# Causal masking of diagonal score blocks in the stick-breaking layer: order and accumulation of the TensorE matmuls

A Trainium2 kernel in raw Bass, reviewed for correctness before it was run.

## The reference

~~~python
import math
import jax, jax.numpy as jnp
from jax import lax
import numpy as np
D_MODEL = 1024
BATCH = 1
SEQ = 1024
DEPTH = 2
DEC_BATCH = 1
DEC_SEQ = 32
PAST_LEN = 512
CHUNK = 64
QBLK = 128
PLE_DIM = 256
ROPE_THETA = 500000.0
EPS = 1e-6
NEG_INF = -1e30
A_HEADS = 8
A_DH = 64
A_WIDTH = A_HEADS * 2 * A_DH
A_ROT = A_DH // 4
B_HEADS = 16
B_DH = 64
B_WIDTH = B_HEADS * B_DH
N_A = (DEPTH + 1) // 2
N_B = DEPTH // 2
kernel_name = 'hybrid_diffattn_stickbreak_stream_step'
def _rmsnorm(x, g):
    xf = x.astype(jnp.float32)
    y = xf * lax.rsqrt(jnp.mean(xf * xf, axis=-1, keepdims=True) + EPS)
    return (y * g.astype(jnp.float32)).astype(x.dtype)
def _rope(x, pos):
    half = A_ROT // 2
    inv = ROPE_THETA ** (-jnp.arange(half, dtype=jnp.float32) * 2.0 / A_ROT)
    ang = pos.astype(jnp.float32)[:, None] * inv[None, :]
    shape = (1, x.shape[1]) + (1,) * (x.ndim - 3) + (half,)
    c = jnp.cos(ang).reshape(shape)
    s = jnp.sin(ang).reshape(shape)
    xf = x.astype(jnp.float32)
    x1 = xf[..., :half]
    x2 = xf[..., half:A_ROT]
    out = jnp.concatenate([x1 * c - x2 * s, x2 * c + x1 * s, xf[..., A_ROT:]], axis=-1)
    return out.astype(x.dtype)
def _sweep(block_fn, q, q_pos):
    b, t = q.shape[:2]
    if t <= QBLK:
        return block_fn(q, q_pos)
    nb = t // QBLK
    qb = jnp.moveaxis(q.reshape((b, nb, QBLK) + q.shape[2:]), 1, 0)
    pb = q_pos.reshape(nb, QBLK)
    ob = lax.map(lambda a: block_fn(a[0], a[1]), (qb, pb))
    return jnp.moveaxis(ob, 0, 1).reshape((b, t) + ob.shape[3:])
def _with_past(new, past, pos):
    if past is None:
        return new, pos
    k_pos = jnp.concatenate([jnp.arange(past.shape[1], dtype=jnp.int32), pos])
    return jnp.concatenate([past.astype(new.dtype), new], axis=1), k_pos
def _diff_attn(h, pos, w_in, lq1, lk1, lq2, lk2, sub_g, w_out, lam_init, k_past, v_past):
    b, t, _ = h.shape
    q, k, v, g = jnp.split(h @ w_in, 4, axis=-1)
    q = _rope(q.reshape(b, t, A_HEADS, 2, A_DH), pos)
    k = _rope(k.reshape(b, t, A_HEADS, 2, A_DH), pos)
    v = v.reshape(b, t, A_HEADS, 2 * A_DH)
    k_all, k_pos = _with_past(k, k_past, pos)
    v_all, _ = _with_past(v, v_past, pos)
    f32 = jnp.float32
    lam = (jnp.exp(jnp.sum(lq1.astype(f32) * lk1.astype(f32)))
           - jnp.exp(jnp.sum(lq2.astype(f32) * lk2.astype(f32))) + lam_init)
    kf = k_all.astype(f32)
    vf = v_all.astype(f32)
    k_chunk = k_pos // CHUNK
    def block(qb, qpb):
        s = jnp.einsum('bqhcd,bkhcd->bhcqk', qb.astype(f32), kf) * (A_DH ** -0.5)
        mask = k_chunk[None, :] <= (qpb // CHUNK)[:, None]
        pr = jax.nn.softmax(jnp.where(mask, s, NEG_INF), axis=-1)
        w = pr[:, :, 0] - lam * pr[:, :, 1]
        return jnp.einsum('bhqk,bkhe->bqhe', w, vf)
    o = _sweep(block, q, pos)
    o = _rmsnorm(o, sub_g) * (1.0 - lam_init)
    o = o.reshape(b, t, A_WIDTH).astype(h.dtype) * jax.nn.silu(g)
    return o @ w_out, k, v
def _stick_breaking(h, pos, w_in, w_out, k_past, v_past):
    b, t, _ = h.shape
    q, k, v, g = jnp.split(h @ w_in, 4, axis=-1)
    q = q.reshape(b, t, B_HEADS, B_DH)
    k = k.reshape(b, t, B_HEADS, B_DH)
    v = v.reshape(b, t, B_HEADS, B_DH)
    k_all, k_pos = _with_past(k, k_past, pos)
    v_all, _ = _with_past(v, v_past, pos)
    f32 = jnp.float32
    kf = k_all.astype(f32)
    vf = v_all.astype(f32)
    def block(qb, qpb):
        z = jnp.einsum('bqhd,bkhd->bhqk', qb.astype(f32), kf) * (B_DH ** -0.5)
        valid = k_pos[None, :] < qpb[:, None]
        log_keep = jnp.where(valid, jax.nn.log_sigmoid(-z), 0.0)
        after = lax.cumsum(log_keep, axis=3, reverse=True) - log_keep
        a = jnp.where(valid, jnp.exp(jax.nn.log_sigmoid(z) + after), 0.0)
        return jnp.einsum('bhqk,bkhd->bqhd', a, vf)
    o = _sweep(block, q, pos)
    o = o.reshape(b, t, B_WIDTH).astype(h.dtype) * jax.nn.silu(g)
    return o @ w_out, k, v
def _trunk(x, p, pos, a_norm_g, a_w_in, a_lam_q1, a_lam_k1, a_lam_q2, a_lam_k2, a_subln_g, a_w_out,
           b_norm_g, b_w_in, b_w_out, ple_w_proj, ple_w_gate, final_norm_g,
           a_k_past, a_v_past, b_k_past, b_v_past):
    ak, av, bk, bv = [], [], [], []
    for i in range(DEPTH):
        j = i // 2
        if i % 2 == 0:
            lam_init = 0.8 - 0.6 * math.exp(-0.3 * i)
            y, k, v = _diff_attn(_rmsnorm(x, a_norm_g[j]), pos, a_w_in[j], a_lam_q1[j], a_lam_k1[j],
                                 a_lam_q2[j], a_lam_k2[j], a_subln_g[j], a_w_out[j], lam_init,
                                 None if a_k_past is None else a_k_past[j],
                                 None if a_v_past is None else a_v_past[j])
            ak.append(k)
            av.append(v)
        else:
            y, k, v = _stick_breaking(_rmsnorm(x, b_norm_g[j]), pos, b_w_in[j], b_w_out[j],
                                      None if b_k_past is None else b_k_past[j],
                                      None if b_v_past is None else b_v_past[j])
            bk.append(k)
            bv.append(v)
        x = x + y
        x = x + jax.nn.sigmoid(x @ ple_w_gate[i]) * (p[i] @ ple_w_proj[i])
    return _rmsnorm(x, final_norm_g), jnp.stack(ak), jnp.stack(av), jnp.stack(bk), jnp.stack(bv)
def setup_inputs(seed: int = 0) -> dict:
    key = jax.random.key(seed)
    ks = jax.random.split(key, 24)
    f32 = jnp.float32
    def nrm(k, shape, scale=1.0):
        return jax.random.normal(k, shape, f32) * scale
    return {
        'x_prompt': nrm(ks[0], (BATCH, SEQ, D_MODEL)),
        'x_sample': nrm(ks[1], (DEC_BATCH, DEC_SEQ, D_MODEL)),
        'cache_a_k': nrm(ks[2], (N_A, DEC_BATCH, PAST_LEN, A_HEADS, 2, A_DH)),
        'cache_a_v': nrm(ks[3], (N_A, DEC_BATCH, PAST_LEN, A_HEADS, 2 * A_DH)),
        'cache_b_k': nrm(ks[4], (N_B, DEC_BATCH, PAST_LEN, B_HEADS, B_DH)),
        'cache_b_v': nrm(ks[5], (N_B, DEC_BATCH, PAST_LEN, B_HEADS, B_DH)),
        'p_prompt': nrm(ks[6], (DEPTH, BATCH, SEQ, PLE_DIM)),
        'p_sample': nrm(ks[7], (DEPTH, DEC_BATCH, DEC_SEQ, PLE_DIM)),
        'a_norm_g': 1.0 + nrm(ks[8], (N_A, D_MODEL), 0.02),
        'a_w_in': nrm(ks[9], (N_A, D_MODEL, 4 * A_WIDTH), D_MODEL ** -0.5),
        'a_lam_q1': nrm(ks[10], (N_A, A_DH), 0.1),
        'a_lam_k1': nrm(ks[11], (N_A, A_DH), 0.1),
        'a_lam_q2': nrm(ks[12], (N_A, A_DH), 0.1),
        'a_lam_k2': nrm(ks[13], (N_A, A_DH), 0.1),
        'a_subln_g': 1.0 + nrm(ks[14], (N_A, 2 * A_DH), 0.02),
        'a_w_out': nrm(ks[15], (N_A, A_WIDTH, D_MODEL), A_WIDTH ** -0.5),
        'b_norm_g': 1.0 + nrm(ks[16], (N_B, D_MODEL), 0.02),
        'b_w_in': nrm(ks[17], (N_B, D_MODEL, 4 * B_WIDTH), D_MODEL ** -0.5),
        'b_w_out': nrm(ks[18], (N_B, B_WIDTH, D_MODEL), B_WIDTH ** -0.5),
        'ple_w_proj': nrm(ks[19], (DEPTH, PLE_DIM, D_MODEL), PLE_DIM ** -0.5),
        'ple_w_gate': nrm(ks[20], (DEPTH, D_MODEL, D_MODEL), D_MODEL ** -0.5),
        'final_norm_g': 1.0 + nrm(ks[21], (D_MODEL,), 0.02),
    }
def reference(x_prompt, x_sample, cache_a_k, cache_a_v, cache_b_k, cache_b_v, p_prompt, p_sample,
              a_norm_g, a_w_in, a_lam_q1, a_lam_k1, a_lam_q2, a_lam_k2, a_subln_g, a_w_out,
              b_norm_g, b_w_in, b_w_out, ple_w_proj, ple_w_gate, final_norm_g):
    pos_p = jnp.arange(x_prompt.shape[1], dtype=jnp.int32)
    pos_s = cache_a_k.shape[2] + jnp.arange(x_sample.shape[1], dtype=jnp.int32)
    y_prompt, ak_p, av_p, bk_p, bv_p = _trunk(
        x_prompt, p_prompt, pos_p, a_norm_g, a_w_in, a_lam_q1, a_lam_k1, a_lam_q2, a_lam_k2,
        a_subln_g, a_w_out, b_norm_g, b_w_in, b_w_out, ple_w_proj, ple_w_gate, final_norm_g,
        None, None, None, None)
    y_sample, ak_s, av_s, bk_s, bv_s = _trunk(
        x_sample, p_sample, pos_s, a_norm_g, a_w_in, a_lam_q1, a_lam_k1, a_lam_q2, a_lam_k2,
        a_subln_g, a_w_out, b_norm_g, b_w_in, b_w_out, ple_w_proj, ple_w_gate, final_norm_g,
        cache_a_k, cache_a_v, cache_b_k, cache_b_v)
    return (y_prompt, y_sample, ak_p, av_p, bk_p, bv_p, ak_s, av_s, bk_s, bv_s)
_drawn_inputs = setup_inputs
def setup_inputs(seed=0):
    import zlib
    import numpy as np
    out = dict(_drawn_inputs(seed))
    spreads = {}
    factors = {'a_norm_g': 2.985,
     'a_lam_q1': 8.0,
     'a_subln_g': 7.198,
     'b_norm_g': 8.066,
     'final_norm_g': 7.545,
     'cache_a_v': 2.882,
     'cache_b_k': 2.742,
     'a_lam_q2': 3.006}
    for name, (base, spread) in spreads.items():
        noise = np.random.default_rng([zlib.crc32(name.encode()), seed]).standard_normal(out[name].shape)
        drawn = base * np.exp(spread * noise) if base else spread * noise
        out[name] = __import__('jax').numpy.asarray(drawn.astype(out[name].dtype))
    for name, factor in factors.items():
        out[name] = (out[name] * factor).astype(out[name].dtype)
    return out
~~~

## The kernel before

This version passed the check below.

Parts that the change does not touch are left out, as marked.

~~~python
import math
from contextlib import ExitStack
import numpy as np
import concourse.bass as bass
from concourse import mybir
F32 = mybir.dt.float32
F32R = mybir.dt.float32r
ACT = mybir.ActivationFunctionType
ALU = mybir.AluOpType
AX = mybir.AxisListType
P = 128
D = 1024
KT = D // P
SEQ, DEC, PAST = 1024, 32, 512
ROWS = SEQ + DEC
NT = SEQ // P
PADDED = SEQ + P
GROUPS = D // P
DH = 64
STAGES = 4
PB = PAST // P
PLE = 256
PT = PLE // P
CHUNK = 64
EPS = 1e-6
QC = 512
NEG = -1e30
SOFT_MAX = 40.0
TURN_BANKS = 3
CHUNKS = [(0, QC), (QC, QC), (SEQ, DEC)]
GC = ROWS // 3
GATES = [(c * GC, GC) for c in range(3)]
GATED = (2, 3, 3)
TILES = [(t, P) for t in range(NT)] + [(NT, DEC)]
PIECES = [(0, 3 * P), (3 * P, 3 * P), (6 * P, 2 * P + DEC)]
STAGE = 2 * D
LOADED = GROUPS - 1
AREA = 2 * 3 * D
HEADS = 2
CREDIT = 1
# ... lines 41 to 52 left out
def semaphores(nc, ctx, name, per):
    made = {x: nc.alloc_semaphore(f"{name}_{x}") for x in per}
# ... lines 55 to 59 left out
    return made
def start_credits(eng, S, part=0, parts=1):
    for sem in list(S.values())[part::parts]:
        eng.sem_inc(sem, CREDIT)
# ... lines 64 to 78 left out
def lift_phase(nc, top, x_in, norm_gain, ident, h, tables, lams, sub_gain, neg_lam, gain, first_weights, stage, area):
    lam_init = 0.8 - 0.6 * math.exp(-0.3 * 0)
    SLOTS = 4
    with ExitStack() as ctx:
        sb = lambda n, s, dt=F32: ctx.enter_context(nc.sbuf_tensor(f"lift_{n}", s, dt))
# ... lines 84 to 86 left out
        ps = ctx.enter_context(nc.psum_tensor("lift_ps", [P, SLOTS, KT, P], F32))
        names = ["lams", "lam_step", "lam_exp", "tables", "ident", "norm_gain", "sum", "log", "rstd", "h", "turned",
                 "high", "low", "staged", "w_high", "fill"] + [f"x{s}" for s in range(SLOTS)]
        S = {x: nc.alloc_semaphore(f"lift_{x}") for x in names}
# ... lines 91 to 115 left out
        def _(act):
            act.dma_start(ident[0][:, :], ident[1]).then_inc(S["ident"], 16)
            for n, row in enumerate(lams):
                act.dma_start(rows[:, n, :], row.to_broadcast([P, DH])).then_inc(S["lams"], 16)
            act.dma_start(gain[:, :], sub_gain.rearrange("o p -> p o")).then_inc(S["lams"], 16)
            act.preload_act_table_set("natural_log_exp_and_others")
# ... lines 122 to 192 left out
def diff_layer(nc, top, name, h, w_in, k_past, v_past, k_out, v_out, o_dram, w_out, ident, neg_lam, gain, cos, sin, stage, area, pj):
    NQ = 3 * P
    UNITS = [(qb * P, P, (qb + 1) * P) for qb in range(NT)] + [(SEQ, DEC, PAST + DEC)]
    AHEAD = 2
    LAST = 13
    GATE_AT = {9: 0, 10: 1, 11: 2}
    PAST_AT = 6
    WEIGHTS_AT = {9: range(0, 3), 10: range(3, 6), 11: range(6, KT)}
    GATE_WEIGHTS_AT = {12: 0, 13: 1}
    BLOCKS_AT = {12: range(0, 2), 13: range(2, 4)}
    OUT_AT = {9: 0, 10: 1}
    VALUES_AFTER = (4, 8)
# ... lines 205 to 210 left out
    with ExitStack() as ctx:
        sb = lambda n, s, dt=F32: ctx.enter_context(nc.sbuf_tensor(f"{name}_{n}", s, dt))
        pb = lambda n, s: ctx.enter_context(nc.psum_tensor(f"{name}_{n}", s, F32))
# ... lines 214 to 235 left out
        S = semaphores(nc, ctx, name, table)
# ... lines 237 to 651 left out
        def _(pe):
# ... lines 653 to 671 left out
            EARLY, LATE = range(0, 5), range(5, KT)
# ... lines 673 to 678 left out
            def body(r, more):
# ... lines 680 to 743 left out
                def variance(c):
# ... lines 745 to 748 left out
                    elif c == 1:
                        pe.wait_ge(S["moved"], at.all("moved"))
                    pe.matmul(var_bank(c)[:, 0:cn], mean[:, :], squares(c), start=True, stop=True).then_inc(S["var"], 1)
                def gate_project(c, ks):
                    if ks[0] == 0:
# ... lines 754 to 827 left out
def stick_layer(nc, top, name, h, w_in, k_past, v_past, k_out, v_out, o_dram, w_out, ident, masks, stage, norm, area, pj):
    NQ = 3 * P
    PAIRS = [(0, b) for b in range(4)] + [(1, 0), (2, 0)] + [(1, b) for b in range(1, 8)]
    UNITS = [(c, b, hd) for c, b in PAIRS for hd in range(1 if c == 2 else 2)]
    NP, N, SPLIT = len(PAIRS), len(UNITS), len(UNITS) - 1
    SAMPLE = PAIRS.index((2, 0))
    CARRIED = sum(c < 2 and b > 0 for c, b in PAIRS)
    SB = PB + 1
    SN = SB * DEC
    AHEAD = 6
    GATE_AT = {3: 0, 4: 1, 5: 2}
    TILE_AT = {0: 6, 1: 7, 2: 8, 8: 1, 9: 2, 10: 3, 11: 4}
    WEIGHTS_AT = {3: range(0, 4), 5: range(4, KT)}
    GATE_WEIGHTS_AT = {8: 0, 9: 1}
    BLOCKS_AT = {6 + k: k for k in range(LOADED)}
    OUT_AT = {3: 0, 5: 1}
    STORED = (0, 2, 1)
# ... lines 845 to 850 left out
    values_of = lambda t: PAIRS.index((1, t)) + 1
    def span(c, b):
        q = max(0, b * P - c * QC)
        return q, QC - q, b >= 4 * c
    with ExitStack() as ctx:
        sb = lambda n, s, dt=F32: ctx.enter_context(nc.sbuf_tensor(f"{name}_{n}", s, dt))
        pb = lambda n, s: ctx.enter_context(nc.psum_tensor(f"{name}_{n}", s, F32))
# ... lines 858 to 882 left out
        S = semaphores(nc, ctx, name, table)
# ... lines 884 to 893 left out
        by_token = lambda t, part: norm["token"][0:TILES[t][1], part, t:t + 1]
        def bank(s):
            return sc[:, 2 * (pair(s) % 2) + UNITS[s][2], :]
        def views(s):
            c, b, hd = UNITS[s]
            if c == 2:
# ... lines 900 to 985 left out
        def _(act):
# ... lines 987 to 1002 left out
            def body(r, more):
# ... lines 1004 to 1047 left out
                for i in range(NP + 1):
# ... lines 1049 to 1069 left out
                    if more and i in GATE_WEIGHTS_AT:
                        act.wait_ge(S["g_ready"], at.all("g_ready"))
                        split_gate(r + 1, GATE_WEIGHTS_AT[i])
                    if not more and i in OUT_AT:
                        n = OUT_AT[i]
                        act.wait_ge(S["pj_tok"], at.all("pj_tok"))
                        act.wait_ge(S["first_out"], 32 + 1)
                        act.activation(mix_weights(area, n)[0][:, 0:KT, :], out_raw(n), ACT.Copy).then_inc(S["out_high"], 1)
                    if not more and i in BLOCKS_AT:
                        k = BLOCKS_AT[i]
                        act.wait_ge(S["g_ready"], at.all("g_ready"))
# ... lines 1081 to 1096 left out
                    if more:
# ... lines 1098 to 1105 left out
                        if i == 13:
                            next_tokens(5)
                if not more:
                    for n, c in enumerate(STORED):
                        act.wait_ge(S["o_ready"], at.nth("o_ready", n + 1))
# ... lines 1111 to 1122 left out
        def _(dve):
# ... lines 1124 to 1128 left out
            for q in range(DEC, P, DEC):
                dve.memset(tok[q:q + DEC, NT, :], 0.0)
            dve.tensor_scalar(hide[:, :], masks["strict"][:, :], -1.0, -NEG, ALU.add, ALU.mult)
            dve.tensor_copy(unit[:, :], ident[:, :])
            dve.tensor_copy(tri[:, :], masks["neg_tri"][:, :])
            for hd in range(2):
                f = slice(hd * DH, (hd + 1) * DH)
                dve.memset(half[:, hd, f].bitcast(F32), -1.0)
                dve.memset(half[:, 1 - hd, f].bitcast(F32), 0.0)
# ... lines 1138 to 1141 left out
            def split_gate(g, half_):
                ks = slice(4 * half_, 4 * half_ + 4)
                dve.wait_ge(S["gw_high"], Count(table, g).nth("gw_high", half_ + 1))
                dve.tensor_tensor(wg[1][:, ks, :], raw_gate, wg[0][:, ks, :].bitcast(F32), ALU.subtract).then_inc(S["gw_low"], 1)
# ... lines 1146 to 1150 left out
            def body(r, more):
                at, ahead = Count(table, r), Count(table, r + 1)
                def softplus(s):
                    c = UNITS[s][0]
                    slot, x, sp, _ = views(s)
                    dve.wait_ge(S["log"], at.next("log"))
                    if s < 2:
                        dve.wait_ge(S["low"], at.before("low"))
                    elif UNITS[s - 2][0] == 2:
                        dve.wait_ge(S["after"], at.nth("after", s - 1))
                    else:
# ... lines 1162 to 1180 left out
                def split(s):
                    n = split_before(s)
                    if n >= 4:
                        old = [x for x in range(s) if UNITS[x][0] < 2][n - 4]
                        dve.wait_ge(S["after"], at.nth("after", old + 1))
                        dve.wait_ge(S["sums"], at.nth("sums", carried(pair(old))))
# ... lines 1187 to 1189 left out
                    high, low = halves(s)
                    sp = views(s)[2]
                    dve.wait_ge(S["soft"], at.nth("soft", s + 1))
                    dve.tensor_copy(high, sp).then_inc(S["high"], 1)
                    dve.wait_ge(S["high"], at.nth("high", n + 1))
                    dve.tensor_tensor(low, sp, high.bitcast(F32), ALU.subtract).then_inc(S["low"], 1)
                def add(i):
                    c, b = PAIRS[i]
                    c0, cn = CHUNKS[c]
                    dve.wait_ge(S["pv"], at.nth("pv", i + 1))
                    if c == 2:
                        dve.wait_ge(S[f"o_stored{c}"], at.before(f"o_stored{c}"))
                        dve.tensor_copy(o[:, c0:], acc[:, 0:cn]).then_inc(S["sampled"], 1)
                        return
                    q = span(c, b)[0]
                    if b == 0:
                        dve.wait_ge(S[f"o_stored{c}"], at.before(f"o_stored{c}"))
                        dve.tensor_copy(o[:, c0:c0 + cn], acc[:, :]).then_inc(S["added"], 1)
                        return
                    dve.wait_ge(S["scaled"], at.nth("scaled", carried(i)))
                    out = o[:, c0 + q:c0 + cn]
                    dve.tensor_tensor(out, acc[:, q:], out, ALU.add).then_inc(S["added"], 1)
                def finish(c):
# ... lines 1213 to 1216 left out
                    else:
                        dve.wait_ge(S["added"], at.nth("added", added(PAIRS.index((c, 4 * c + 3)))))
                    dve.wait_ge(S["g_done"], at.nth("g_done", GATED[c]))
                    dve.tensor_tensor(out, out, gate[:, c0:c0 + cn], ALU.mult).then_inc(S["o_ready"], 1)
# ... lines 1221 to 1230 left out
                def gate_soft(c):
                    g = gtmp[:, c % 2, :]
                    dve.wait_ge(S["g_log"], at.next("g_log"))
                    dve.scalar_tensor_tensor(out=g, in0=gate[:, gate_cols(c)], scalar=-1.0, in1=g, op0=ALU.mult,
                                             op1=ALU.max).then_inc(S["g_soft"], 1)
                for i in range(NP + 1):
                    if i >= 2:
                        add(i - 2)
                    if i < NP:
                        for s in units(i):
                            softplus(s)
                            if UNITS[s][0] < 2:
                                split(s)
                    if i - 1 in GATE_AT:
# ... lines 1245 to 1248 left out
                    if more and i in GATE_WEIGHTS_AT:
                        split_gate(r + 1, GATE_WEIGHTS_AT[i])
                    if not more and i in OUT_AT:
                        n = OUT_AT[i]
                        high, low = mix_weights(area, n)
                        dve.wait_ge(S["out_high"], n + 1 + 1)
                        dve.tensor_tensor(low[:, 0:KT, :], out_raw(n), high[:, 0:KT, :].bitcast(F32),
                                          ALU.subtract).then_inc(S["out_low"], 1)
                    if not more and i in BLOCKS_AT:
                        k = BLOCKS_AT[i]
                        dve.wait_ge(S["block_high"], k + 1 + 1)
# ... lines 1260 to 1273 left out
                    if more and 8 <= i <= 12:
                        turned_low(ahead, i - 8)
                add(NP - 1)
                finish(1)
                if not more:
                    for n, c in enumerate(STORED):
                        dve.wait_ge(S["block_high"], LOADED + n + 1 + 1)
# ... lines 1281 to 1290 left out
        def _(pool):
# ... lines 1292 to 1296 left out
            def body(r, more):
                at = Count(table, r)
                def scale(i):
                    c, b = PAIRS[i]
                    c0, cn = CHUNKS[c]
                    n, q = carried(i), span(c, b)[0]
                    pool.wait_ge(S["keep"], at.nth("keep", n))
                    pool.wait_ge(S["added"], at.nth("added", added(i - 1)))
                    out = o[:, c0 + q:c0 + cn]
                    pool.tensor_tensor(out, out, kept[n % 2][:, q:], ALU.mult).then_inc(S["scaled"], 1)
                def gate_product(c):
                    g = gate[:, gate_cols(c)]
                    pool.wait_ge(S["g_sig"], at.next("g_sig"))
                    pool.tensor_tensor(g, g, gtmp[:, c % 2, :], ALU.mult).then_inc(S["g_done"], 1)
                for i in range(1, NP + 1):
                    if PAIRS[i - 1][1] > 0:
                        scale(i - 1)
                    if i - 2 in GATE_AT:
# ... lines 1315 to 1317 left out
        def _(pe):
            start_credits(pe, S, 4, 5)
            def project(at, t, half_):
                n = TILES[t][1]
                rows = slice(t * P, t * P + n)
                for k in range(4 * half_, 4 * half_ + 4):
                    if t == 0:
                        pe.wait_ge(S["w_low"], at.nth("w_low", k + 1))
                    last = three(pe, pj[0:n, t % 2, 0:NQ], [x[:, k, rows] for x in h], [x[:, k, :] for x in w],
                                 k == 0, k == KT - 1, skip_group_check=True)
                if half_:
                    last.then_inc(S["pj_tok"], 1)
# ... lines 1330 to 1336 left out
                last.then_inc(S["turned"], 1)
            def begin_output(k):
                pe.wait_ge(S["block_low"], k + 1 + 1)
                for u in range(HEADS):
                    rows = slice(PIECES[u][0], PIECES[u][0] + PIECES[u][1])
                    three(pe, pj[:, u, 0:PIECES[u][1]], [x[:, k, :] for x in mix_weights(area, 0)],
                          [x[:, k, rows] for x in h], k == 0, False, skip_group_check=True)
            def body(r, more):
                at, ahead = Count(table, r), Count(table, r + 1)
                masked = dict(start=False, stop=True, skip_group_check=True)
                def scores(i):
                    c, b = PAIRS[i]
                    if i >= 2:
                        pe.wait_ge(S["a"], at.nth("a", through(i - 2)))
                    else:
                        pe.wait_ge(S["a"], at.before("a"))
                    if i == 0:
                        pe.wait_ge(S["turned_low"], at.nth("turned_low", 4))
                    if (c, b) == (1, 0):
                        pe.wait_ge(S["turned_low"], at.nth("turned_low", NT))
                    if c == 2:
                        pe.wait_ge(S["turned_low"], at.all("turned_low"))
                        pe.wait_ge(S["past_low"], at.all("past_low"))
                        high, low = qk
                        slot = views(units(i)[0])[0]
                        for b in range(SB):
                            for n, (x, y) in enumerate(((0, high), (1, high), (0, low))):
                                for hd in range(2):
                                    f = slice(hd * DH, (hd + 1) * DH)
                                    keys = kpt[x][f, b * P:(b + 1) * P] if b < PB else qk[x][f, 1, SEQ:]
                                    last = pe.matmul(slot[:, hd, b * DEC:(b + 1) * DEC], keys, y[f, 0, SEQ:ROWS],
                                                     start=b == 0 and n == 0, stop=n == 2, skip_group_check=True)
                        for hd in range(2):
                            last = pe.matmul(slot[:, hd, PB * DEC:], unit[:, :], hide[:, 0:DEC], **masked)
                        last.then_inc(S["z"], 1)
                        return
                    q = span(c, b)[0]
                    high, low = qk
                    for n, (x, y) in enumerate(((high, high), (low, high), (high, low))):
                        for s in units(i):
                            f = slice(UNITS[s][2] * DH, (UNITS[s][2] + 1) * DH)
                            last = pe.matmul(bank(s)[:, q:], x[f, 1, b * P:(b + 1) * P],
                                             y[f, 0, c * QC + q:(c + 1) * QC], start=n == 0, stop=n == 2,
                                             skip_group_check=True)
                            if n == 2 and not span(c, b)[2]:
                                last.then_inc(S["z"], 1)
                    if span(c, b)[2]:
                        for s in units(i):
                            pe.matmul(views(s)[0][:, 0:P], unit[:, :], hide[:, :], **masked).then_inc(S["z"], 1)
                def after(s):
                    c, b, hd = UNITS[s]
                    slot, _, sp, _ = views(s)
                    add = dict(start=False, stop=True, skip_group_check=True)
                    pe.wait_ge(S["soft"], at.nth("soft", s + 1))
                    if c == 2:
                        for hd in range(2):
                            pe.matmul(slot[:, hd, 0:PB * DEC], masks["neg_ones"][:, :],
                                      rs[:, hd].rearrange("p b n -> p (b n)"), **add)
                            last = pe.matmul(slot[:, hd, :], masks["neg_tri"][:, :], sp[:, hd, :], **add)
                    else:
                        pe.wait_ge(S["low"], at.nth("low", split_before(s) + 1))
                        for part in halves(s):
                            last = pe.matmul(slot, tri[:, :], part, **add)
                    last.then_inc(S["after"], 1)
                def column_sums(i):
                    n, q = carried(i), span(*PAIRS[i])[0]
                    if n == 1:
                        pe.wait_ge(S["past_low"], at.all("past_low"))
                    else:
                        pe.wait_ge(S["keep"], at.nth("keep", n - 1))
                    for hd, s in enumerate(units(i)):
                        for k, part in enumerate(halves(s)):
                            last = pe.matmul(third[:, q:], half[:, hd, :], part, start=hd + k == 0, stop=hd + k == 2)
                    last.then_inc(S["sums"], 1)
                def values(i):
                    c, b = PAIRS[i]
                    pe.wait_ge(S["a"], at.nth("a", through(i)))
                    if i == 0:
                        pe.wait_ge(S["added"], at.before("added"))
                    elif PAIRS[i - 1][0] == 2:
                        pe.wait_ge(S["sampled"], at.nth("sampled", 1))
                    else:
                        pe.wait_ge(S["added"], at.nth("added", added(i - 1)))
                    if c == 2:
                        a = a_[units(i)[0] % 4]
                        for b in range(SB):
                            for hd in range(2):
                                f = slice(hd * DH, (hd + 1) * DH)
                                v = vp[:, b, f] if b < PB else tok[:, NT, 2 * P + hd * DH:2 * P + (hd + 1) * DH]
                                col = hd * SN + b * DEC
                                last = pe.matmul(acc[f, 0:DEC], v, a[:, col:col + DEC], start=b == 0,
                                                 stop=b == PB, skip_group_check=True)
                    else:
                        q = span(c, b)[0]
                        for s in units(i):
                            hd = UNITS[s][2]
                            last = pe.matmul(acc[hd * DH:(hd + 1) * DH, q:],
                                             tok[:, b, 2 * P + hd * DH:2 * P + (hd + 1) * DH],
                                             a_[s % 4][:, q:], start=True, stop=True, skip_group_check=True)
                    last.then_inc(S["pv"], 1)
                def gate_project(c, half_):
                    if half_ == 0:
                        if c == 0:
                            pe.wait_ge(S["gw_low"], at.all("gw_low"))
                            pe.wait_ge(S["turned_low"], at.nth("turned_low", NT))
                        elif c == 1:
                            pe.wait_ge(S["turned_low"], at.all("turned_low"))
                        else:
                            pe.wait_ge(S["g_normed"], at.nth("g_normed", 1))
                    for k in range(4 * half_, 4 * half_ + 4):
                        last = three(pe, gate_bank(c), [x[:, k, :] for x in wg],
                                     [x[:, k, gate_cols(c)] for x in h], k == 0, k == KT - 1, skip_group_check=True)
                    if half_:
                        last.then_inc(S["g_ready"], 1)
                def free_bank(t):
                    if t >= 2:
                        which = at if t >= AHEAD else ahead
                        pe.wait_ge(S["turned_low"], which.nth("turned_low", t - 1))
                    else:
                        pe.wait_ge(S["g_normed"], at.nth("g_normed", t + 2))
                for i in range(NP + 1):
                    if i < NP:
                        scores(i)
                    if i >= 2:
                        values(i - 2)
                    if i >= 1:
                        for s in units(i - 1):
                            after(s)
                        if PAIRS[i - 1][1] > 0:
                            column_sums(i - 1)
                    if i < 3:
                        t = TILE_AT[i]
                        free_bank(t)
                        project(at, t, 0)
                        turn(at, t - 1)
                        project(at, t, 1)
                    if i == 1:
                        pe.wait_ge(S["past"], at.nth("past", 32))
                        pe.wait_ge(S["keep"], at.before("keep"))
                        for b in range(PB):
                            last = pe.transpose(third[:, b * P:(b + 1) * P], kp[:, b, :], ident[:, :])
                        last.then_inc(S["past_turned"], 1)
                    if i in GATE_AT:
                        gate_project(GATE_AT[i], 0)
                        if i == 3:
                            turn(at, NT)
                        gate_project(GATE_AT[i], 1)
                    if more:
                        if i == 6:
                            free_bank(0)
                            project(ahead, 0, 0)
                        if i == 7:
                            project(ahead, 0, 1)
                        if 8 <= i <= 11:
                            t = TILE_AT[i]
                            free_bank(t)
                            project(ahead, t, 0)
                            turn(ahead, t - 1)
                            project(ahead, t, 1)
                        if i == 12:
                            free_bank(5)
                            project(ahead, 5, 0)
                            turn(ahead, 4)
                        if i == 13:
                            project(ahead, 5, 1)
                    elif 7 <= i <= NP:
                        if i == 7:
                            pe.wait_ge(S["g_normed"], at.all("g_normed"))
                            pe.wait_ge(S["out_low"], 1 + 1)
                        begin_output(i - 7)
                values(NP - 1)
            first = Count(table, 0)
            for t in range(AHEAD):
                if t >= 2:
                    pe.wait_ge(S["turned_low"], first.nth("turned_low", t - 1))
                project(first, t, 0)
                if t > 0:
                    turn(first, t - 1)
                project(first, t, 1)
                if t == 0:
                    pe.wait_ge(S["gw_low"], first.all("gw_low"))
            pe.wait_ge(S["fill"], 1 + 1)
            pe.wait_ge(S["pads"], 1 + 1)
            groups(pe, body)
def mix_phase(nc, top, name, h, h_offset, stage, area, area_offset, pj, x_in, x_out, p_in, w_out, w_gate, w_proj, ident, norm=None, staged=(),
              final_gain=None):
    final = final_gain is not None
    NP = len(PIECES)
    PASSES = [[0, 1], [2]] if final else [[0, 1, 2]]
    VISITS = [("out", n, n) for n in range(KT)] + [("gate", n, KT + n) for n in range(KT)]
    BLOCKS = [x[0:2] for x in VISITS]
    slot = [m % 2 for m in range(2 * KT)]
    if final:
        VISITS += [("gate", KT - 1, 2 * KT - 1), ("gate", KT - 2, 2 * KT - 2)]
        for n in reversed(range(KT - 2)):
            VISITS.append(("gate", n, len(BLOCKS)))
            BLOCKS.append(("gate", n))
            slot.append(len(BLOCKS) % 2)
    units_at, tiles_at = [], []
    OUT_UNITS, GATE_UNITS = [], []
    for i, (kind, n, m) in enumerate(VISITS):
        which = OUT_UNITS if kind == "out" else GATE_UNITS
        here = range(NP) if kind == "out" else PASSES[i >= 2 * KT]
        units_at.append([len(which) + j for j in range(len(here))])
        which += [(n, c) for c in here]
        tiles_at.append([i - 2 * KT - 1] if 2 * KT < i <= 2 * KT + 6 else [])
    through = lambda i: units_at[i][-1] + 1
    before = lambda m: max((x for x in range(m) if slot[x] == slot[m]), default=None)
    last_visit = lambda m: max(i for i, x in enumerate(VISITS) if x[2] == m)
# ... lines 1546 to 1549 left out
    P_AT = {2 * t + 2: t for t in range(NT + 1)}
    SUMS = 3
    summed = lambda v: sum(GATE_UNITS[x][0] > 0 for x in range(v + 1))
    with ExitStack() as ctx:
        sb = lambda n, s, dt=F32: ctx.enter_context(nc.sbuf_tensor(f"{name}_{n}", s, dt))
        pb = lambda n, s: ctx.enter_context(nc.psum_tensor(f"{name}_{n}", s, F32))
# ... lines 1556 to 1577 left out
        S = {x: nc.alloc_semaphore(f"{name}_{x}") for x in names}
# ... lines 1579 to 1583 left out
        raw = lambda m: stage[:, slot[m] * D:(slot[m] + 1) * D].rearrange("p (k n) -> p k n", n=P)
        cols = lambda c: slice(PIECES[c][0], PIECES[c][0] + PIECES[c][1])
        tiles = lambda c: [(t, n) for t, n in TILES if PIECES[c][0] <= t * P < PIECES[c][0] + PIECES[c][1]]
        tile_cols = lambda t: slice(t * P, t * P + TILES[t][1])
        yb = lambda i: (pj, more_y)[i // 2][:, i % 2, :]
        y_bank = lambda u: yb(u % 4)[:, 0:PIECES[OUT_UNITS[u][1]][1]]
# ... lines 1590 to 1592 left out
        sig_of = lambda v: sig[:, v % 2, 0:PIECES[GATE_UNITS[v][1]][1]]
        x1_of = lambda part, unit: x1[part][:, unit[0], cols(unit[1])]
        x2_of = lambda v: x2[:, GATE_UNITS[v][0], cols(GATE_UNITS[v][1])] if final else x2[:, v % SUMS, 0:PIECES[GATE_UNITS[v][1]][1]]
        turned_bank = lambda t: (gb_[0:DEC, 0, :, :] if t == NT else (pj, more_y)[t % 2][0:TILES[t][1], :, :]
# ... lines 1597 to 1599 left out
        def _(sp):
            def load_x(n):
                if n >= 2:
                    sp.wait_ge(S["added" if final else "y"], NP * (n - 1))
                sem = S[f"x_loaded{n % 2}"]
                if final:
                    sp.dma_start(xs[:, n % 2, 0:ROWS], x_in[n, :, :]).then_inc(sem, 32)
                else:
                    f = slice(n * P, (n + 1) * P)
                    sp.dma_start(xs[:, n % 2, 0:SEQ].rearrange("p (t f) -> p t f", f=P),
                                 x_in[0:SEQ, f].rearrange("(t p) f -> p t f", p=P)).then_inc(sem, 16)
# ... lines 1611 to 1616 left out
            def load_w(m):
                kind, n = BLOCKS[m]
                f = slice(n * P, (n + 1) * P)
                if before(m) >= HEADS:
                    sp.wait_ge(S["w_low"], before(m) + 1 - HEADS)
# ... lines 1622 to 1640 left out
            load_w(2)
            if not final:
                for k in range(KT):
                    sp.dma_start(gain[:, k:k + 1], norm["gain"][:, k * P:(k + 1) * P].rearrange("o p -> p o")
                                 ).then_inc(S["gain"], 16)
            for i, (kind, n, m) in enumerate(VISITS):
                for j in splits_at[i + 2] if i + 2 < len(VISITS) else ():
                    load_w(j)
                if kind == "out":
                    if n + 2 < KT:
                        load_x(n + 2)
                    for u in units_at[i]:
                        if u in P_AT and P_AT[u] + 2 <= NT:
                            load_p(P_AT[u] + 2)
                elif not final and i > KT:
                    for v in units_at[i - 1]:
                        store(v)
# ... lines 1658 to 1676 left out
        def _(act):
            act.wait_ge(S["fill"], 1)
            def split_high(m):
                act.wait_ge(S[f"w_loaded{slot[m]}"], arrived(m))
                i = last_visit(before(m))
                act.wait_ge(S["y" if VISITS[i][0] == "out" else "gt"], through(i))
                high = w[slot[m]][0]
                ins = act.activation(high[:, 0:KT, :], raw(m), ACT.Copy)
# ... lines 1685 to 1732 left out
            for i, (kind, n, m) in enumerate(VISITS):
                for j in splits_at[i]:
                    split_high(j)
                if not final and i == KT:
                    act.wait_ge(S["gain"], 16 * KT)
                for u in units_at[i]:
# ... lines 1739 to 1742 left out
                    else:
                        sigmoid_log(u)
                        sigmoid(u)
                        if not final and u > 0:
                            square(u - 1)
                            next_high(u - 1)
# ... lines 1749 to 1753 left out
            else:
                square(len(GATE_UNITS) - 1)
                next_high(len(GATE_UNITS) - 1)
                act.wait_ge(S["staged"], 16 * len(staged))
                act.wait_ge(S["gt"], through(2 * KT - 2))
                for k in range(STAGES):
                    act.activation(w_in[0][:, k, :], raw_in(k), ACT.Copy).then_inc(S["in_high"], 1)
                act.wait_ge(S["mean"], 1)
                out, by_token = norm["row"], norm["token"]
                for c in range(NP):
                    act.activation(out[:, cols(c)], yb(c)[:, 0:PIECES[c][1]], ACT.Ln, bias=eps[:, 0:1]).then_inc(S["mean_log"], 1)
                act.activation(by_token[:, 1, :], yb(3)[:, 0:NT + 1], ACT.Ln, bias=eps[:, 0:1]).then_inc(S["mean_log"], 1)
                act.wait_ge(S["mean_log"], NP + 1)
                act.activation(by_token[:, 1, :], by_token[:, 1, :], ACT.Exp, scale=-0.5).then_inc(S["rstd"], 1)
                act.activation(out[:, :], out[:, :], ACT.Exp, scale=-0.5)
                act.wait_ge(S["rstd"], 1)
                act.activation(by_token[:, 0, :], by_token[:, 1, :], ACT.Copy, scale=DH ** -0.5)
        @block.vector
        def _(dve):
            dve.memset(eps[:, :], EPS)
            if not final:
                dve.memset(mean[:, :], 1.0 / D)
                dve.memset(acc[:, ROWS:], 0.0)
# ... lines 1777 to 1790 left out
            def x1_low(u):
                unit = OUT_UNITS[u]
                dve.wait_ge(S["x1_high"], u + 1)
                dve.tensor_tensor(x1_of(1, unit), y_bank(u), x1_of(0, unit).bitcast(F32), ALU.subtract).then_inc(S["x1_low"], 1)
            def p_low(t):
                dve.wait_ge(S["p_high"], t + 1)
# ... lines 1797 to 1850 left out
        def _(pool):
            def whole(v):
# ... lines 1853 to 1856 left out
                if not final and v >= SUMS:
                    pool.wait_ge(S["h_low"], v - SUMS + 1)
                    pool.wait_ge(S["squared"], v - SUMS + 1)
                    pool.wait_ge(S[f"stored{v % SUMS}"], 16 * (v // SUMS))
                pool.tensor_tensor(x2_of(v), x1_of(0, unit).bitcast(F32), x1_of(1, unit).bitcast(F32), ALU.add).then_inc(S["sum"], 1)
            def add(v):
                pool.wait_ge(S["sum"], v + 1)
                pool.wait_ge(S["prod"], v + 1)
                pool.tensor_tensor(x2_of(v), x2_of(v), sig_of(v), ALU.add).then_inc(S["x2"], 1)
            def accumulate(v):
# ... lines 1867 to 1870 left out
                if summed(v) > NP:
                    pool.wait_ge(S["acc"], summed(v - NP))
                pool.tensor_tensor(acc[:, cols(c)], acc[:, cols(c)], sq[:, v % 2, 0:PIECES[c][1]], ALU.add).then_inc(S["acc"], 1)
            for v in range(len(GATE_UNITS)):
# ... lines 1875 to 1881 left out
        def _(pe):
# ... lines 1883 to 1959 left out
            else:
                pe.wait_ge(S["acc"], NP * (KT - 1))
                for c in range(NP):
                    pe.matmul(yb(c)[:, 0:PIECES[c][1]], mean[:, :], acc[:, cols(c)], start=True, stop=True)
# ... lines 1964 to 1972 left out
def build(nc, A, out):
    y, ak, av, bk, bv = out
    top = ExitStack()
    with top:
        internal = lambda n, s: nc.dram_tensor(n, s, F32, kind="Internal").ap()
        x_mid = internal("x_mid", (KT, P, ROWS))
        o_dram = internal("o_t", (GROUPS, P, ROWS))
        ident = top.enter_context(nc.sbuf_tensor("ident", [P, P], F32))
        masks = {n: top.enter_context(nc.sbuf_tensor(n, s, F32)) for n, s in
                 (("neg_tri", [P, P]), ("neg_ones", [P, P]), ("strict", [P, P]))}
        h_offset = -(-nc.sbuf_base // 32) * 32
        h = [top.enter_context(nc.sbuf_tensor(f"h_{n}", [P, KT, ROWS], F32R)) for n in ("high", "low")]
        stage = top.enter_context(nc.sbuf_tensor("stage", [P, STAGE], F32))
        area_offset = -(-nc.sbuf_base // 32) * 32
        area = top.enter_context(nc.sbuf_tensor("area", [P, AREA], F32R))
        with ExitStack() as a:
            sb = lambda n, s: a.enter_context(nc.sbuf_tensor(n, s, F32))
# ... lines 1990 to 1996 left out
            pj = top.enter_context(nc.psum_tensor("pj", [P, HEADS, 512], F32))
            diff_layer(nc, top, "la", h, A["a_w_in"], A["cache_a_k"], A["cache_a_v"], ak, av, o_dram, A["a_w_out"],
                       ident, neg_lam, gain, cos, sin, stage, area, pj)
        with ExitStack() as b:
            sb = lambda n, s: b.enter_context(nc.sbuf_tensor(n, s, F32))
# ... lines 2002 to 2008 left out
def constants():
# ... lines 2010 to 2015 left out
    wide = lambda a: np.ascontiguousarray(
        np.tile(a.astype(np.float32), (1, 8)).reshape(NT + 1, P, 4, 16).transpose(1, 0, 2, 3))
    i = np.arange(P)
    strict = (i[:, None] < i[None, :]).astype(np.float32)
    return {"c_cos": wide(np.cos(ang)), "c_sin": wide(np.sin(ang)), "c_ident": np.eye(P, dtype=np.float32),
            "c_neg_tri": -(i[:, None] >= i[None, :]).astype(np.float32),
            "c_neg_ones": np.full((P, P), -1.0, np.float32), "c_strict": strict,
            "c_strict_sample": np.ascontiguousarray(np.tile(strict[:, None, :DEC], (1, 2, 1)))}
def kernel(**inputs):
# ... lines 2025 to 2042 left out
    A = {k: nc.dram_tensor(f"in_{k}", v.shape, F32, kind="ExternalInput").ap() for k, v in arrays.items()}
    names = ["y", "ak", "av", "bk", "bv"]
    out = [nc.dram_tensor(f"out_{n}", (ROWS, D), F32, kind="ExternalOutput").ap() for n in names]
# ... lines 2046 to 2055 left out
~~~

## The change

In the stick-breaking layer, the matmul that adds the causal mask to a diagonal block came after the three score products, so it lay between the products and the `z` signal. The change moves it ahead of the products. A new `mask(i)` writes the mask into the score bank at the end of the previous trip, as soon as the bank is free, and the score products then accumulate onto it. The first product is split into the 128 masked columns, which accumulate, and the remaining columns, which start fresh, so `z` can be raised on the last score matmul.

~~~diff
--- before.py
+++ after.py
@@ -1369,21 +1369,32 @@
                         for hd in range(2):
                             last = pe.matmul(slot[:, hd, PB * DEC:], unit[:, :], hide[:, 0:DEC], **masked)
                         last.then_inc(S["z"], 1)
                         return
-                    q = span(c, b)[0]
+                    q, _, diagonal = span(c, b)
                     high, low = qk
                     for n, (x, y) in enumerate(((high, high), (low, high), (high, low))):
-                        for s in units(i):
-                            f = slice(UNITS[s][2] * DH, (UNITS[s][2] + 1) * DH)
-                            last = pe.matmul(bank(s)[:, q:], x[f, 1, b * P:(b + 1) * P],
-                                             y[f, 0, c * QC + q:(c + 1) * QC], start=n == 0, stop=n == 2,
-                                             skip_group_check=True)
-                            if n == 2 and not span(c, b)[2]:
-                                last.then_inc(S["z"], 1)
-                    if span(c, b)[2]:
-                        for s in units(i):
-                            pe.matmul(views(s)[0][:, 0:P], unit[:, :], hide[:, :], **masked).then_inc(S["z"], 1)
+                        parts = [(q, QC, n == 0)]
+                        if diagonal and n == 0:
+                            parts = [(q, q + P, False)] + [(q + P, QC, True)] * (q + P < QC)
+                        for lo, hi, first in parts:
+                            for s in units(i):
+                                f = slice(UNITS[s][2] * DH, (UNITS[s][2] + 1) * DH)
+                                last = pe.matmul(bank(s)[:, lo:hi], x[f, 1, b * P:(b + 1) * P],
+                                                 y[f, 0, c * QC + lo:c * QC + hi], start=first, stop=n == 2,
+                                                 skip_group_check=True)
+                                if n == 2:
+                                    last.then_inc(S["z"], 1)
+                def mask(i):
+                    if not span(*PAIRS[i][0:2])[2] or PAIRS[i][0] == 2:
+                        return
+                    if i >= 2:
+                        pe.wait_ge(S["a"], at.nth("a", through(i - 2)))
+                    else:
+                        pe.wait_ge(S["a"], at.before("a"))
+                    for s in units(i):
+                        pe.matmul(views(s)[0][:, 0:P], unit[:, :], hide[:, :], start=True, stop=False,
+                                  skip_group_check=True)
                 def after(s):
                     c, b, hd = UNITS[s]
                     slot, _, sp, _ = views(s)
                     add = dict(start=False, stop=True, skip_group_check=True)
@@ -1454,8 +1465,10 @@
                         pe.wait_ge(S["turned_low"], which.nth("turned_low", t - 1))
                     else:
                         pe.wait_ge(S["g_normed"], at.nth("g_normed", t + 2))
                 for i in range(NP + 1):
+                    if i == 0:
+                        mask(0)
                     if i < NP:
                         scores(i)
                     if i >= 2:
                         values(i - 2)
@@ -1503,8 +1516,10 @@
                         if i == 7:
                             pe.wait_ge(S["g_normed"], at.all("g_normed"))
                             pe.wait_ge(S["out_low"], 1 + 1)
                         begin_output(i - 7)
+                    if i + 1 < NP:
+                        mask(i + 1)
                 values(NP - 1)
             first = Count(table, 0)
             for t in range(AHEAD):
                 if t >= 2:
~~~

## The check

The check is the build for the chip, then a run in the instruction-level simulator with its race detector on. The run must end, and the outputs must be finite and agree with the reference within bounds. The ways it can end:

A. it passes
B. a data race: two accesses to the same memory (SBUF, PSUM or DRAM) that nothing orders, a PSUM bank conflict among them
C. a semaphore race: a wait that different increments can meet, or an increment or clear that is not ordered with a wait and can change what the wait sees
D. deadlock or hang: instructions wait on each other for ever, whether the build finds the cycle, the simulator stops, or the run times out
E. NaN or inf turns up in an output or on the way
F. wrong values: finite, but they differ from the reference by more than the check allows
G. a read of memory that was never written or still holds another tile's data, or an access out of bounds
H. the build refuses the kernel: no space, an operand or instruction that the hardware rules do not allow, or a check of the builder such as low-precision accumulation
I. the chip stops the program with an error

## The review, before the run

**PSUM score banks, written bits (least trust).** `bank(s)` is `sc[:, 2 * (pair(s) % 2) + UNITS[s][2], :]`. It has 512 fp32 columns, which is one whole 2 KiB bank per head.

The Trainium skill's PSUM page states that a matmul with the start flag clears the written bits of the entire bank in the quadrants it writes. It does not clear only the columns it writes. A later matmul without the flag adds where the bit is set and overwrites where it is clear.

Trace pair (0, 0), with q = 0, `diagonal` true and M = 128, so all four quadrants are involved:

1. `mask(0)`: `start=True` on columns 0:128. All bits are cleared, then 0:128 set. The data is the mask.
2. n = 0, part `(q, q + P, False)`: columns 0:128 become mask + high·high.
3. n = 0, part `(q + P, QC, True)`: columns 128:512 are written, but the start flag clears the bits of the whole bank, 0:128 included. The data in 0:128 stays and its bits are now clear.
4. n = 1, `start=False` on 0:512: columns 128:512 accumulate, but 0:128 are overwritten with the small low-part product alone.
5. n = 2 adds the other small product.

The diagonal 128×128 block therefore loses both the -1e30 mask and the main high·high term. What is left is a near-zero score with no causality.

This hits every diagonal pair with q + P < QC: b = 0, 1, 2 in chunk 0 and b = 4, 5, 6 in chunk 1. Blocks 3 and 7 have q = 384, produce no second part, and are correct. With `False` on the second part, the bits cleared by the mask matmul would have made those columns overwrite, as intended.

Does the simulator clear by bank? The untouched sample path says yes. It uses `start=b == 0 and n == 0` and lets b = 1..4 begin with `start=False` in fresh columns of the same bank. Pair 5 reuses banks that earlier pairs wrote, and in later rounds full-width pairs have set every column. That path is right only if one start clears the whole bank, and the version before passed. `skip_group_check=True` silences any group-check complaint about the second start.

**Effect.** Later keys in the block get weight through `a`, and real scores become about zero. `after` still accumulates, because n = 1 sets all bits in q:QC. Everything stays finite: unmasked scores near zero give ordinary softplus and exp values. `y` for the prompt rows is wrong in six of eight query tiles. `bk` and `bv` come from projections and are unaffected.

**Bank reuse.** `mask(i)` waits on `a` through pair i-2, or `at.before("a")`, exactly as `scores(i)` does. Pair 12 and the next round's pair 0 share parity 0, and `at.before("a")` covers that. Safe.

**Deadlock.** `mask(i + 1)` waits for the `a` of pair i-1, whose `after` was issued earlier in trip i. Only `scores(i + 1)` follows, with the same wait. No cycle.

**`z` counts.** At n = 2, `parts` has one entry, so each unit gives one increment, diagonal or not. This matches the old count.

**`unit` and `hide`.** DVE writes them in its preamble. PE waits on `gw_low`, which DVE raises later in its own order, and on `fill` before the body, so the earlier mask read should still be ordered.

**Shapes.** Both sides of each part use `lo:hi`, at most 512 columns. The sample pair and pairs (1, 0) to (1, 3) are skipped by the `diagonal` test. No empty slice arises at q = 384.

**Numerics.** Adding scores onto -1e30 instead of the reverse would be harmless had the bits survived.

Chances: A 6%, B 3%, C 1%, D 1%, E 3%, F 83%, G 1%, H 1%, I 1%.

Forecast: F.

## The result

The version gave wrong values.

~~~text
output 0 (1, 1024, 1024): relative error 1.159e+00 (under 2e-2 is asked for); farthest at (0, 130, 243): 22.441774368286133 for -23.764211654663086
output 1 (1, 32, 1024): relative error 3.234e-05 (under 2e-2 is asked for); farthest at (0, 11, 829): 19.080354690551758 for 19.08243751525879
output 2 (1, 1, 1024, 8, 2, 64): relative error 6.354e-07 (under 2e-2 is asked for); farthest at (0, 0, 654, 5, 0, 34): 10.230974197387695 for 10.230996131896973
output 3 (1, 1, 1024, 8, 128): relative error 6.362e-07 (under 2e-2 is asked for); farthest at (0, 0, 532, 3, 36): 10.877472877502441 for 10.877452850341797
output 4 (1, 1, 1024, 16, 64): relative error 9.375e-06 (under 2e-2 is asked for); farthest at (0, 0, 735, 2, 46): 26.90165901184082 for 26.90235137939453
output 5 (1, 1, 1024, 16, 64): relative error 9.355e-06 (under 2e-2 is asked for); farthest at (0, 0, 793, 13, 40): -30.167022705078125 for -30.167695999145508
output 6 (1, 1, 32, 8, 2, 64): relative error 4.926e-07 (under 2e-2 is asked for); farthest at (0, 0, 22, 2, 0, 29): -6.356724262237549 for -6.356736183166504
output 7 (1, 1, 32, 8, 128): relative error 4.923e-07 (under 2e-2 is asked for); farthest at (0, 0, 15, 3, 94): 7.554898262023926 for 7.554910182952881
output 8 (1, 1, 32, 16, 64): relative error 9.673e-06 (under 2e-2 is asked for); farthest at (0, 0, 0, 13, 2): 22.413986206054688 for 22.41446304321289
output 9 (1, 1, 32, 16, 64): relative error 9.582e-06 (under 2e-2 is asked for); farthest at (0, 0, 0, 15, 25): 26.034217834472656 for 26.03475570678711
~~~

## The repair

A later version passed the same check. Against the failing version:

~~~diff
--- before.py
+++ after.py
@@ -1367,29 +1367,25 @@
                                     last = pe.matmul(slot[:, hd, b * DEC:(b + 1) * DEC], keys, y[f, 0, SEQ:ROWS],
                                                      start=b == 0 and n == 0, stop=n == 2, skip_group_check=True)
                         for hd in range(2):
                             last = pe.matmul(slot[:, hd, PB * DEC:], unit[:, :], hide[:, 0:DEC], **masked)
                         last.then_inc(S["z"], 1)
                         return
                     q, _, diagonal = span(c, b)
                     high, low = qk
                     for n, (x, y) in enumerate(((high, high), (low, high), (high, low))):
-                        parts = [(q, QC, n == 0)]
-                        if diagonal and n == 0:
-                            parts = [(q, q + P, False)] + [(q + P, QC, True)] * (q + P < QC)
-                        for lo, hi, first in parts:
-                            for s in units(i):
-                                f = slice(UNITS[s][2] * DH, (UNITS[s][2] + 1) * DH)
-                                last = pe.matmul(bank(s)[:, lo:hi], x[f, 1, b * P:(b + 1) * P],
-                                                 y[f, 0, c * QC + lo:c * QC + hi], start=first, stop=n == 2,
-                                                 skip_group_check=True)
-                                if n == 2:
-                                    last.then_inc(S["z"], 1)
+                        for s in units(i):
+                            f = slice(UNITS[s][2] * DH, (UNITS[s][2] + 1) * DH)
+                            last = pe.matmul(bank(s)[:, q:], x[f, 1, b * P:(b + 1) * P],
+                                             y[f, 0, c * QC + q:(c + 1) * QC], start=n == 0 and not diagonal,
+                                             stop=n == 2, skip_group_check=True)
+                            if n == 2:
+                                last.then_inc(S["z"], 1)
                 def mask(i):
                     if not span(*PAIRS[i][0:2])[2] or PAIRS[i][0] == 2:
                         return
                     if i >= 2:
                         pe.wait_ge(S["a"], at.nth("a", through(i - 2)))
                     else:
                         pe.wait_ge(S["a"], at.before("a"))
                     for s in units(i):
                         pe.matmul(views(s)[0][:, 0:P], unit[:, :], hide[:, :], start=True, stop=False,
~~~

## Why

The fault is in how `scores` splits the first product on a diagonal block: `parts = [(q, q + P, False)] + [(q + P, QC, True)] * (q + P < QC)`. The second part starts a fresh accumulation in the same PSUM bank that already holds the mask and the first part. `bank(s)` is 512 fp32 columns for one head, a whole 2 KiB bank, and every one of these matmuls writes 128 partitions.

The Trainium skill's PSUM page says that a start matmul clears the written bits of the whole bank in the quadrants it writes, leaves the data, and sets bits only on its own columns. A matmul without start adds where the bit is set and overwrites where it is clear.

Pair (0, 1) has q = 128. For each head the order is:

1. `mask(1)`, `start=True`, columns 128:256. These now hold the mask, with their bits set.
2. n = 0, first part, `start=False`, columns 128:256. These hold mask + high·high.
3. n = 0, second part, `start=True`, columns 256:512. The clear takes the bits of 128:256 as well.
4. n = 1, `start=False`, columns 128:512. Columns 256:512 accumulate, but 128:256 are overwritten with low·high.
5. n = 2, `start=False`. high·low is added.

Columns 128:256 end with neither the -1e30 mask nor the high·high product. Those queries give weight to keys that should be hidden, and the scores of the allowed keys in that block are nearly zero. All values stay finite.

The farthest element reported, `(0, 130, 243): 22.441774368286133 for -23.764211654663086`, is token 130, a query of this block. The same sequence applies to b = 0, 1, 2 and 4, 5, 6. Blocks 3 and 7 have q + P = 512, so the list multiplication drops the second part and no second start occurs.

The other outputs agree with this. Output 1, the sample rows, takes the `c == 2` path, which the change left alone, and its error is 3.234e-05. Outputs 2 to 9 are keys and values, which these scores do not feed.

The repair removes `parts` and issues one matmul per product over `q:`, with `start=n == 0 and not diagonal`. On a diagonal block the only start is now the one in `mask(i)`. That start clears the bank and sets bits on the 128 masked columns alone. The n = 0 product then adds onto the mask there, and overwrites in q + P:QC because those bits are clear. This cures the arithmetic.

The two runs also show that, in the simulator, the clear reaches past a start's own columns. If a start cleared only its own columns, the failing version would have been right in its diagonal score blocks. The repaired one would have added stale sums from the earlier pair in q + P:QC. The opposite happened.

The repair keeps the early `mask(i + 1)` at the end of the trip, its waits on `a`, `stop=False` in the mask, and the `z` increment on the last product. None of these is at fault.

The tool names only one farthest element of output 0. That query tiles 3 and 7 came out right follows from the code but was not run separately.

## On a chip

Yes: the skill's PSUM page reports the bank-wide clear as measured on trn2, and says that a group whose bits another group's start has cleared gives wrong numbers with no error. The kernel would silently lose the causal mask and the main score term in six of the eight diagonal blocks; the run on a chip itself is not shown.

## The review in hindsight

The review named the cause and chose the letter that came. The deciding step was its item 3: "the start flag clears the bits of the whole bank, 0:128 included". It got there by following the bits of the mask's columns through every later matmul into that bank, instead of reading the column ranges as independent.

It also asked whether the simulator follows that rule, and answered from the untouched sample path, where one start serves five column blocks in a version that had passed. The line it proposed, `False` on the second part, has the same effect as the repair: no start after the mask.

Its forecast that `bk` and `bv` would survive is borne out by outputs 4, 5, 8 and 9. Its count of affected blocks follows from the code; the tool's text shows one element, token 130, which lies in one of them.

One place was left soft: the early mask's read of `unit` and `hide` "should still be ordered". That was not proved from the lines printed. The repaired version keeps the mask where it was and passes with the race detector on, so no fault was found there.

## What to carry to other kernels

When a change splits a matmul by columns, or adds a seed matmul ahead of it, list every start flag that falls in that bank and quadrant between the first write and the last accumulation. A start clears the written bits of the whole bank in the quadrants it writes, so a second one turns the next accumulation in the other columns into an overwrite. Check, for each quadrant, that the start sits on the first matmul of that use of the bank that writes it, and that no later one there carries a start while a sum there is still open; in that quadrant, columns that no matmul has written since the start are overwritten by the next matmul without it.
